# A change to a kernel

A Trainium2 kernel in raw Bass. Each change is traced through the code before it is run; then its result is given, and at the end why.

## The inputs

From the reference program:

~~~python
D_MODEL = 1024
BATCH = 1
SEQ = 256
DEPTH = 1
HEAD_DIM = 64
DIL_GROUPS = ((128, 1), (512, 4), (2048, 16))
DIL_HEADS = 4
DIL_WIDTH = len(DIL_GROUPS) * DIL_HEADS * HEAD_DIM
DIL_OUT = DIL_HEADS * HEAD_DIM
SWA_Q_HEADS = 16
SWA_KV_HEADS = 2
SWA_REP = SWA_Q_HEADS // SWA_KV_HEADS
SWA_WINDOW = 128
SWA_Q_WIDTH = SWA_Q_HEADS * HEAD_DIM
SWA_KV_WIDTH = SWA_KV_HEADS * HEAD_DIM
N_ALIBI_HEADS = SWA_Q_HEADS + len(DIL_GROUPS) * DIL_HEADS
ATTN_BLOCK = 128
SPLIT_SIZES = (DIL_WIDTH, DIL_WIDTH, DIL_WIDTH, SWA_Q_WIDTH, SWA_KV_WIDTH, SWA_KV_WIDTH, D_MODEL, D_MODEL)
SPLIT_POINTS = tuple(sum(SPLIT_SIZES[:i + 1]) for i in range(len(SPLIT_SIZES) - 1))
IN_COLS = sum(SPLIT_SIZES)
N_EXPERTS = 32
TOP_K = 4
D_FF = 1024
SWIGLU_LIMIT = 7.0
SWIGLU_ALPHA = 1.702
MOE_BLOCK = 128
LN_EPS = 1e-5
DEEPNORM_ALPHA = (2 * DEPTH) ** 0.25
DEEPNORM_BETA = (8 * DEPTH) ** -0.25
NEG_INF = -1e30
DEPTH_2 = 2
GRID_W = 64
CTX_LEN = 256
N_MIXERS = 2
CHUNK = 128
A_HEADS = 8
def setup_inputs(seed=0):
    out = dict(first_inputs(seed))
    for name, value in second_inputs(seed + 1).items():
        if name != "x":
            out[name + "_2"] = value
    return out
def setup_inputs(seed=0):
    import zlib
    import numpy as np
    out = dict(_drawn_inputs(seed))
    spreads = {}
    factors = {'sinks': 4.695,
     'b_gate': 6.561,
     'b_up': 8.0,
     'b_down': 4.538,
     'ctx_2': 4.363,
     'c_ctx_2': 5.753,
     'b_mod_2': 4.662,
     'a_norm_g_2': 27.799,
     'a_norm_b_2': 30.034,
     'a_b_s_2': 35.668,
     'b_w_gate_2': 4.322,
     'b_gate_bias_2': 8.0,
     'b_gn_g_2': 64.0}
    for name, (base, spread) in spreads.items():
        noise = np.random.default_rng([zlib.crc32(name.encode()), seed]).standard_normal(out[name].shape)
        drawn = base * np.exp(spread * noise) if base else spread * noise
        out[name] = __import__('jax').numpy.asarray(drawn.astype(out[name].dtype))
    for name, factor in factors.items():
        out[name] = (out[name] * factor).astype(out[name].dtype)
    return out
~~~

## The kernel

This version passes the check below. Parts that the changes do not touch are left out, as marked.

~~~python
from contextlib import ExitStack
import numpy as np
import concourse.bass as bass
from concourse import mybir
F32 = mybir.dt.float32
U32 = mybir.dt.uint32
I32 = mybir.dt.int32
ALU = mybir.AluOpType
ACT = mybir.ActivationFunctionType
AX = mybir.AxisListType
P = 128
D = 1024
KT = D // P
T = 256
TT = T // P
HD = 64
# ... lines 17 to 25 left out
NE, TOPK, SLOTS = 32, 4, 64
PASSES = T // SLOTS
PER_EXPERT = 6
LIMIT, SW_ALPHA = 7.0, 1.702
ALPHA2 = 4.0 ** 0.25
SHIFT1, SCALE1, GATE1, SHIFT2, SCALE2, GATE2 = range(6)
PH, PK, NKEY = 8, 16, 128
GH, DK, DV, RANK, TAU = 4, 128, 256, 16, 16.0
CH = 64
LOWEST = -3.0e38
SLOT = KT * 512
NSLOT = 6
class Marks:
    def __init__(self, nc, ctx):
        self.nc, self.ctx, self.sems, self.n, self.spare = nc, ctx, {}, {}, []
# ... lines 41 to 54 left out
    def up(self, ins, name, by=1):
# ... lines 56 to 58 left out
class Chain:
    def __init__(self, marks, eng, name):
        self.marks, self.eng, self.name = marks, eng, name
# ... lines 62 to 65 left out
class Banks:
    def __init__(self, marks):
        self.marks, self.used = marks, [0] * 8
    def plan(self, names, banks):
        table = {}
        for i, name in enumerate(names):
            bank = banks[i % len(banks)]
            table[name] = (bank, self.used[bank])
            self.used[bank] += 1
        return table
    def wait_free(self, pe, where):
        bank, nth = where
        if nth:
            pe.wait_ge(self.marks(f"bank_free{bank}"), nth)
    def fill(self, ins, where):
        ins.then_inc(self.marks(f"bank_full{where[0]}"), 1)
    def wait_full(self, eng, where):
        eng.wait_ge(self.marks(f"bank_full{where[0]}"), where[1] + 1)
    def free(self, ins, where):
        ins.then_inc(self.marks(f"bank_free{where[0]}"), 1)
    def free_chained(self, eng, ins, where):
        ins.then_inc(self.marks(f"bank_free{where[0]}"), 1)
        eng.wait_ge(self.marks(f"bank_free{where[0]}"), where[1] + 1)
class Ring:
    def __init__(self, marks, mem, chunks):
        self.marks, self.mem, self.chunks, self.sent = marks, mem, chunks, 0
        self.at = {}
        for n, (name, _, _) in enumerate(chunks):
            self.at.setdefault(name, n)
    def load(self, sp, end):
        for n in range(self.sent, min(end, len(self.chunks))):
            slot, nth = n % NSLOT, n // NSLOT
            _, src, size = self.chunks[n]
            if nth:
                sp.wait_ge(self.marks(f"chunk_used{slot}"), nth)
            sp.dma_start(self.mem[:, slot, 0:size], src).then_inc(self.marks(f"chunk_in{slot}"), 16)
        self.sent = max(self.sent, min(end, len(self.chunks)))
    def upto(self, name, count):
        return self.at[name] + count + NSLOT
    def wait(self, pe, name, i=0):
        n = self.at[name] + i
        pe.wait_ge(self.marks(f"chunk_in{n % NSLOT}"), 16 * (n // NSLOT + 1))
        return self.mem[:, n % NSLOT, :].rearrange("p (k j) -> p k j", k=KT)
    def used(self, ins, name, i=0):
        ins.then_inc(self.marks(f"chunk_used{(self.at[name] + i) % NSLOT}"), 1)
def products(nc, out, pairs):
    for i, (lhs, rhs) in enumerate(pairs):
        last = nc.tensor.matmul(out, lhs, rhs, start=i == 0, stop=i == len(pairs) - 1)
    return last
class Memory:
    def __init__(self, nc, ctx):
        def sb(name, shape, dtype=F32):
            return ctx.enter_context(nc.sbuf_tensor("sb_" + name, shape, dtype))
        self.ring = sb("ring", [P, NSLOT, SLOT])
        self.arena = sb("arena", [P, 16384])
        self.H = sb("H", [P, 4, D])
        self.X = sb("X", [P, 4, D])
        self.consts = sb("consts", [P, CONST_COLS])
        self.idx = sb("idx", [P, 2 * PK], U32)[:, :]
        self.wts = sb("wts", [P, 4 * PK])
        self.diag = [sb(f"diag{i}", [P, P])[:, :] for i in range(4)]
        self.cur_idx = sb("cur_idx", [P, 2 * PK], U32)
        self.dots = sb("dots", [P, PK])
        self.act = sb("act", [P, PK])
        self.stats = sb("stats", [P, 64])
        self.count = sb("count", [1, 2], I32)
        self.norms, self.rows_sent = 0, 0
        self.ps = ctx.enter_context(nc.psum_tensor("ps", [P, 8, 512], F32))
# ... lines 134 to 136 left out
    def part(self, start, *dims):
        size = int(np.prod(dims))
# ... lines 139 to 166 left out
    for block, (at, nk) in enumerate(((0, 128), (128, 256))):
# ... lines 168 to 173 left out
def attention(nc, d, m, M, banks, ring):
# ... lines 175 to 180 left out
    rows = m.H[:, :, :].rearrange("p a b -> p (a b)")
    xT = rows[:, 0:2048].rearrange("p (k t) -> p k t", k=KT)
    sc = rows[:, 2048:2048 + 2 * 772].rearrange("p (u c) -> p u c", u=2)
# ... lines 184 to 199 left out
    stage = rows[:, 0:1024].rearrange("p (a b) -> p a b", a=2)
    n_mod = 2 * 6 * D // (4 * 512)
    assert len(units) == 4 * n_mod
    mods = banks.plan([("mod", i) for i in range(n_mod)], [7])
    gm = banks.plan([("m", i) for i in range(KT)], [0, 1, 2, 3])
    gx = banks.plan([("x", i) for i in range(4)], [4, 5, 6, 7])
    with nc.Block() as block:
# ... lines 207 to 217 left out
        def _(sp):
# ... lines 219 to 222 left out
            sp.dma_start(sinks, d["sinks"].to_broadcast([P, 16])).then_inc(M("dist_in"), 16)
# ... lines 224 to 228 left out
        def _(pe):
# ... lines 230 to 233 left out
            for n in range(10):
# ... lines 235 to 241 left out
                if n % 2:
                    pe.wait_ge(M(f"bank_full{where[0]}"), where[1] + 1)
                    pe.sem_inc(M(f"chunk_used{(ring.at['w_in'] + n // 2) % NSLOT}"), 1)
# ... lines 245 to 248 left out
            for i in range(4):
# ... lines 250 to 258 left out
                if t:
                    pe.wait_ge(M(f"bank_full{where[0]}"), where[1] + 1)
                    pe.sem_inc(M(f"chunk_used{(ring.at['w_in'] + 5 + piece) % NSLOT}"), 1)
            for n in range(8):
# ... lines 263 to 269 left out
                if n % 2:
                    pe.wait_ge(M(f"bank_full{where[0]}"), where[1] + 1)
                    pe.sem_inc(M(f"chunk_used{(ring.at['w_in'] + 7 + n // 2) % NSLOT}"), 1)
            def scores(u):
# ... lines 274 to 278 left out
                for g in range(blocks(units[u])[0]):
                    if kind == "dil":
                        rows_ = slice((h % 2) * HD, (h % 2) * HD + HD)
                        qt, kt = Q_A + 2 * g + h // 2, K_A + 2 * g + h // 2
                    else:
                        rows_ = slice(g * HD, (g + 1) * HD)
# ... lines 285 to 289 left out
            def modulation(u):
# ... lines 291 to 303 left out
                if quarter == 3:
                    banks.fill(last, where)
                    pe.wait_ge(M(f"bank_full{where[0]}"), where[1] + 1)
                    pe.sem_inc(M(f"chunk_used{(ring.at['w_mod'] + u) % NSLOT}"), 1)
# ... lines 308 to 316 left out
            for u, unit in enumerate(units):
# ... lines 318 to 336 left out
                for g in range(n_seg):
                    for kb in range(nb):
                        i = g * nb + kb
                        if kind == "dil":
                            rows_ = slice((h % 2) * HD, (h % 2) * HD + HD)
                            col, start, stop = g * 256 + h * HD, i == 0, i == n_seg * nb - 1
                        else:
                            rows_ = slice(g * HD, (g + 1) * HD)
# ... lines 345 to 351 left out
            for i in range(KT):
# ... lines 353 to 361 left out
                if j == 3:
                    pe.wait_ge(M(f"bank_full{where[0]}"), where[1] + 1)
                    pe.sem_inc(M(f"chunk_used{(ring.at['w_proj_b'] + i // 4) % NSLOT}"), 1)
                    if i == KT - 1:
                        pe.sem_inc(M(f"chunk_used{ring.at['w_proj_a'] % NSLOT}"), 1)
            pe.wait_ge(M("merged_ready"), KT)
            for i in range(4):
# ... lines 369 to 374 left out
                if t:
                    pe.wait_ge(M(f"bank_full{where[0]}"), where[1] + 1)
                    pe.sem_inc(M(f"chunk_used{(ring.at['w_out'] + half) % NSLOT}"), 1)
        @block.scalar
        def _(act):
# ... lines 380 to 425 left out
            def mod_out(i):
# ... lines 427 to 430 left out
                for g in range(4):
                    which = (4 * (i % (n_mod // 2)) + g) // 2
                    rows_ = slice(32 * g, 32 * g + 2)
# ... lines 434 to 436 left out
                act.wait_ge(M(f"bank_free{where[0]}"), where[1] + 1)
# ... lines 438 to 447 left out
        def _(dve):
            step = Chain(M, dve, "dve_step")
            dve.wait_ge(M("dist_in"), 32)
            def biased(u):
# ... lines 452 to 459 left out
                for g in range(n_seg):
                    if kind == "dil":
                        kindd, slope, col, src = 1 + g, SLOPES[16 + 4 * g + h], g * nk, g * nk
                    else:
                        kindd, slope, col, src = 0, SLOPES[8 * g + h], g * (nk + 1), g * 512
                        nc.vector.tensor_copy(sc[:, u % 2, col + nk:col + nk + 1], sinks[:, 8 * g + h:8 * g + h + 1]).then_inc(M("sink_set"), 1)
# ... lines 466 to 487 left out
            def out_of(u):
# ... lines 489 to 491 left out
                if kind == "dil":
                    rows_, tile = slice((h % 2) * HD, (h % 2) * HD + HD), h // 2
                else:
                    rows_, tile = slice(0, P), 2 + h
# ... lines 496 to 508 left out
            for i in range(KT):
                where = gm["m", i]
                banks.wait_full(dve, where)
                ins = nc.vector.tensor_tensor(tmp, m.ps[:, where[0], :].rearrange("p (a b) -> p a b", a=2), both[:, :, i, :], ALU.mult)
# ... lines 513 to 516 left out
            for i in range(4):
# ... lines 518 to 521 left out
                ins = nc.vector.scalar_tensor_tensor(out=part, in0=part, scalar=ALPHA1, in1=m.ps[:, where[0], :], op0=ALU.mult, op1=ALU.add)
# ... lines 523 to 527 left out
def norm_dve(nc, dve, step, m, M, x, n, out=None):
# ... lines 529 to 544 left out
def load_rows(sp, M, m, sources, places=None):
    for i, src in enumerate(sources):
        sp.dma_start(places[i] if places else row(m, i), src.to_broadcast([P, D])).then_inc(M("rows_in"), 16)
    m.rows_sent += 16 * len(sources)
# ... lines 549 to 551 left out
class Experts:
    def __init__(self, m):
        self.yT = m.part(0, KT, T)
        self.router = m.part(4096, KT, NE)
        self.router_b = m.part(4352, NE)
        self.logits = m.part(4384, TT, NE)
        self.gates = m.part(4448, TT, NE)
        self.chosen = m.part(4512, TT, NE)
        self.place = m.part(4576, TT, NE + 1)
        self.onehot = m.part(4672, NE)
        self.top = m.part(4704, TT, 8)
        self.top_i = m.part(4720, TT, 8)
        self.top_at = m.arena[:, 4736:4744].bitcast(U32)
        self.exp = m.part(4752, 8)
        self.gatesT = m.part(4800, T)
        self.total = m.part(5056, NE + 2)
        self.b_gate = m.part(5120, D)
        self.b_up = m.part(6144, D)
        self.b_down = m.part(7168, D)
        self.pick = m.part(8192, TT, SLOTS)
        self.weigh = m.part(8320, TT, P)
        self.weighT = m.part(8576, T)
        self.xe = m.part(8832, KT, SLOTS)
        self.g = m.part(9344, 512)
        self.sig = m.part(9856, 512)
        self.u = m.part(10368, 512)
        self.h = m.part(10880, 512)
        self.hT = m.part(2048, 4, 2, SLOTS)
        self.ye = m.part(2560, 512)
        self.select = m.part(3072, SLOTS)
def route(nc, d, m, M, banks, ring):
# ... lines 583 to 587 left out
    with nc.Block() as block:
# ... lines 589 to 632 left out
        def _(act):
# ... lines 634 to 643 left out
            for t in range(TT):
                act.wait_ge(M("top_ready"), t + 1)
                nc.scalar.activation(x.exp[:, 0:TOPK], x.exp[:, 0:TOPK], ACT.Exp).then_inc(M("top_exp"), 1)
        @block.vector
        def _(dve):
# ... lines 649 to 656 left out
            for t in range(TT):
# ... lines 658 to 660 left out
                top = x.top[:, t, :]
# ... lines 662 to 681 left out
            for t in range(TT):
                where = small["place", t]
                banks.wait_full(dve, where)
                ins = nc.vector.tensor_tensor(x.place[:, t, 0:NE], m.ps[:, where[0], 0:NE], x.chosen[:, t, :], ALU.mult)
# ... lines 686 to 695 left out
def moe(nc, d, m, M, banks, ring):
    x = Experts(m)
    ch0 = ring.at["moe"]
    slot = [(ch0 + c) % NSLOT for c in range(PER_EXPERT)]
# ... lines 700 to 708 left out
    def at(p, e, base=0):
# ... lines 710 to 714 left out
    def picked(p, e, base=0):
# ... lines 716 to 721 left out
    with nc.Block() as block:
# ... lines 723 to 745 left out
        def _(pe):
# ... lines 747 to 758 left out
            def scatter():
                for n in range(2):
                    rows = slice(n * SLOTS, (n + 1) * SLOTS)
# ... lines 762 to 821 left out
        def _(act):
            def xe_out(p, count):
                act.wait_ge(M(name("gather_done", p)), count)
                nc.scalar.activation(x.xe.rearrange("p a b -> p (a b)"), m.ps[:, 7, :], ACT.Copy).then_inc(M(name("xe_ready", p)), 1)
            def one_pass(p):
                primed(act, p, "weighT_ready", "ye_ready")
                xe_out(p, picked(p, 0, 1))
                with act.Fori(0, NE) as e:
                    act.wait_ge(M(name("g_ready", p)), at(p, e, 1))
                    nc.scalar.activation(x.sig, x.g, ACT.Sigmoid, scale=SW_ALPHA).then_inc(M(name("sig_ready", p)), 1)
                    xe_out(p, picked(p, e, 2))
                    act.wait_ge(M(name("h_turned", p)), at(p, e, 1))
                    nc.scalar.activation(x.hT.rearrange("p a b c -> p (a b c)"), m.ps[:, 6, :], ACT.Copy).then_inc(M(name("hT_ready", p)), 1)
                    act.wait_ge(M(name("added", p)), at(p, e, 2))
                    act.wait_ge(M(name("weigh_turned", p)), at(p, e, 2))
                    nc.scalar.activation(x.weighT, m.ps[:, 4, 0:T], ACT.Copy).then_inc(M(name("weighT_ready", p)), 1)
                    act.wait_ge(M(used_base[5] if p == 0 else "more_used5"), e + nth[5] + 1 if p == 0 else at(p, e, 2))
                    nc.scalar.activation(x.ye, m.ps[:, 6, :], ACT.Copy).then_inc(M(name("ye_ready", p)), 1)
# ... lines 840 to 844 left out
        def _(dve):
# ... lines 846 to 861 left out
            def one_pass(p):
                if p:
# ... lines 864 to 868 left out
                    nc.vector.tensor_scalar(x.place, x.place, -float(SLOTS), None, ALU.add).then_inc(M("shifted_more"), 1)
# ... lines 870 to 901 left out
def mod_row(d, layer, stream, which):
    return d["mod"][layer, stream:stream + 1, which * D:(which + 1) * D]
def modulate(nc, d, m, M, banks, ring, layer, scale, shift, tiles):
    hT = m.part(0, KT, tiles * P)
    plan = banks.plan([(t, n) for t in range(tiles) for n in range(2)], list(range(8)))
    base = M.n.get("h_ready_now", 0)
    with nc.Block() as block:
# ... lines 909 to 916 stand in the diff
            dve.wait_ge(M("rows_in"), m.rows_sent)
            for t in range(tiles):
                modulate_tile(nc, step, m, t, row(m, 2 * (t // 2)), row(m, 2 * (t // 2) + 1))
        @block.tensor
        def _(pe):
            for t in range(tiles):
                turn_h(nc, pe, m, M, banks, plan, t, base + t + 1)
        @block.scalar
        def _(act):
            for t in range(tiles):
                hT_out(nc, act, m, banks, plan, hT, t)
def residual_tile(nc, dve, step, m, M, banks, sums, t, n, gate, g, b):
# ... lines 929 to 931 left out
    for half in range(2):
        where = sums[t, half]
        cols = slice(half * 512, (half + 1) * 512)
        ins = nc.vector.tensor_tensor(tmp[:, cols], m.ps[:, where[0], :], gate[:, cols], ALU.mult)
        banks.free_chained(dve, ins, where)
    step(nc.vector.scalar_tensor_tensor(out=X, in0=X, scalar=ALPHA2, in1=tmp, op0=ALU.mult, op1=ALU.add))
# ... lines 938 to 940 left out
def modulate_tile(nc, step, m, t, scale, shift):
    step(nc.vector.tensor_tensor(m.H[:, t, :], m.X[:, t, :], scale, ALU.mult))
    step(nc.vector.tensor_tensor(m.H[:, t, :], m.H[:, t, :], shift, ALU.add), "h_ready_now")
def turn_h(nc, pe, m, M, banks, plan, t, count):
    pe.wait_ge(M("h_ready_now"), count)
    for n in range(2):
        where = plan[t, n]
        banks.wait_free(pe, where)
        for k in range(4):
            last = nc.tensor.transpose(m.ps[:, where[0], k * P:(k + 1) * P],
                                       m.H[:, t, (4 * n + k) * P:(4 * n + k + 1) * P], m.const("ident"))
        banks.fill(last, where)
def hT_out(nc, act, m, banks, plan, hT, t):
    for n in range(2):
        where = plan[t, n]
        banks.wait_full(act, where)
        banks.free(nc.scalar.activation(hT[:, 4 * n:4 * n + 4, t * P:(t + 1) * P],
                                        m.ps[:, where[0], :].rearrange("p (k c) -> p k c", k=4), ACT.Copy), where)
def chunk_mlp(nc, d, m, M, banks, ring):
    tiles = 4
    hT = m.part(0, KT, tiles * P)
# ... lines 962 to 968 left out
    ends = [m.part(8192 + i * D, D) for i in range(4)]
    mods = [m.part(12288 + i * D, D) for i in range(4)]
    new_hT = m.part(4096, KT, tiles * P)
    norm_rows = m.rows_sent + 32
    base = M.n.get("h_ready_now", 0)
# ... lines 974 to 978 left out
    with nc.Block() as block:
# ... lines 980 to 989 left out
        def _(pe):
            for n in range(4):
# ... lines 992 to 998 left out
                pe.sem_inc(M(f"chunk_used{(ring.at['a_w_in'] + n) % NSLOT}"), 1)
            pe.wait_ge(M("mlp_in"), 32)
            for t in range(tiles):
                pe.wait_ge(M("v_normed"), t + 1)
                for n in range(2):
                    where = mixed[t, n]
                    banks.wait_free(pe, where)
                    for k in range(4):
                        head = 4 * n + k
# ... lines 1008 to 1029 left out
            for n in range(2):
                pe.wait_ge(M(f"bank_full{sums[tiles - 1, n][0]}"), sums[tiles - 1, n][1] + 1)
                pe.sem_inc(M(f"chunk_used{(ring.at['a_w_out'] + n) % NSLOT}"), 1)
# ... lines 1033 to 1065 left out
        def _(dve):
# ... lines 1067 to 1075 left out
            for t in range(tiles):
                dve.wait_ge(M("z_ready"), 3 * tiles + t + 1)
                for n in range(2):
# ... lines 1079 to 1082 left out
                    ins = nc.vector.tensor_tensor(tmp[:, half].rearrange("p (h c) -> p h c", h=4),
                                                  m.ps[:, where[0], :].rearrange("p (h c) -> p h c", h=4), bias, ALU.add)
                    banks.free_chained(dve, ins, where)
                step(nc.vector.tensor_tensor(u[:, t, :], u[:, t, :], tmp, ALU.mult), "gated_ready")
            dve.wait_ge(M("rows_in"), m.rows_sent)
            for t in range(tiles):
                residual_tile(nc, dve, step, m, M, banks, sums, t, n0 + tiles + t + 1, ends[t // 2], ends[2], ends[3])
# ... lines 1090 to 1108 stand in the diff
        @block.sync
        def _(sp):
            sp.dma_start(keys, d["keys"][layer]).then_inc(M("keys_in"), 16)
# ... lines 1112 to 1117 stand in the diff
                where = q["q", h]
                banks.wait_free(pe, where)
                j = h % 4
                last = products(nc, m.ps[:, where[0], 0:tok], [(w[:, k, j * P:(j + 1) * P], hT[:, k, :]) for k in range(KT)])
                banks.fill(last, where)
# ... lines 1123 to 1167 stand in the diff
        self.best_at = part(4 * PK).bitcast(U32).rearrange("p (r k) -> p r k", r=4)
        self.best_i = part(4 * PK).rearrange("p (r k) -> p r k", r=4)
        self.sums = part(2 * PK * PK)
        self.sums_rest = part(2 * PK * PK).rearrange("p (h k) -> p h k", h=2)
        self.top = part(2 * PK).rearrange("p (h k) -> p h k", h=2)
        self.top_at = part(2 * PK).bitcast(U32).rearrange("p (h k) -> p h k", h=2)
        self.part_at = part(2 * PK).bitcast(U32)
        self.parts = part(4 * PK).rearrange("p (n k) -> p n k", n=2)
# ... lines 1176 to 1181 stand in the diff
            self.n += 1
        self.dve.wait_ge(self.M("search_step"), self.total(self.n))
    def stage(self, n, scores_at, exp_count):
        v = self.nc.vector
# ... lines 1186 to 1192 stand in the diff
            self.each([v.max_index(best_at[:, r, 0:8], best[:, r, 0:8], s[:, r, :]) for r in range(4)])
        elif n == 3:
            self.each([v.match_replace(out=rest[:, r, :], in_to_replace=best[:, r, 0:8], in_values=s[:, r, :], imm_value=LOWEST)
                       for r in range(4)])
        elif n == 4:
            self.each([v.max(best[:, r, 8:16], rest[:, r, :]) for r in range(4)])
        elif n == 5:
            self.each([v.max_index(best_at[:, r, 8:16], best[:, r, 8:16], rest[:, r, :]) for r in range(4)])
        elif n == 6:
            four = best.rearrange("p (a h) k -> p a h k", a=2)
            first = four[:, 0, :, :].rearrange("p h (k o) -> p h k o", o=1).to_broadcast([P, 2, PK, PK])
# ... lines 1204 to 1221 left out
        elif n in (14, 15):
            half, rows_ = n - 14, 2 * PK
# ... lines 1224 to 1231 left out
        elif n == 16:
            z3 = self.z.rearrange("p (a h o) -> p a h o", a=2, o=1)
            self.each([v.tensor_copy(self.z[:, 0:2], top[:, :, 0])])
            v.tensor_tensor(top, top, z3[:, 0, :, :].to_broadcast([P, 2, PK]), ALU.subtract).then_inc(self.M("peer_top"), 1)
        elif n == 17:
            self.dve.wait_ge(self.M("peer_exp"), exp_count)
# ... lines 1238 to 1243 left out
        elif n == 19:
            self.each([v.scalar_tensor_tensor(out=self.m.idx, in0=self.found[:, 0, :], scalar=float(NKEY), in1=self.found[:, 1, :],
                                              op0=ALU.mult, op1=ALU.add)])
SEARCH_END = 19
SEARCH_STEPS = 1 + 4 * 5 + 2 + 2 * 5 + 4 + 6 + 1 + 2 + 1 + 1
BUFS, LOT = 8, 4
def peer(nc, d, m, M, banks, layer, tiles, first, out_dram=None):
# ... lines 1251 to 1257 stand in the diff
    cur = [m.cur_idx[:, 0:PK], m.cur_idx[:, PK:2 * PK]]
    sums = banks.plan([(t, n) for t in range(tiles) for n in range(2)], list(range(2 * tiles)))
    pairs = PH // 2
    slots = PH * PK
    with nc.Block() as block:
# ... lines 1263 to 1268 stand in the diff
                    sp.wait_ge(M("x_done"), x_base + t + 1)
                    sp.dma_start(view[:, t, :], m.X[:, t, :]).then_inc(M("stored"), 16)
                sp.wait_ge(M("stored"), 16 * tiles)
        @block.gpsimd
        def _(pool):
            for t in range(tiles):
                with pool.Fori(0, pairs) as i:
                    for hh in range(2):
                        done = i * 2 * PK + ((first + t) * slots + hh * PK)
                        pool.wait_ge(M("idx_ready"), i * 2 + ((first + t) * PH + layer + hh + 1))
                        for lot in range(PK // LOT):
                            for table, bufs, free, arrived in ((d[f"u{layer}"], u_buf, "u_free", "u_in"),
                                                               (d[f"v{layer}"], v_buf, "v_free", "v_in")):
                                for j in range(LOT):
                                    k = lot * LOT + j
                                    b = k % BUFS
                                    pool.wait_ge(M(free), done + k + 1)
# ... lines 1286 to 1289 left out
        def _(dve):
            def arrivals(t, i, hh, k):
                return 16 * (((first + t) * slots + hh * PK + k) // BUFS + 1) + i * (16 * 2 * PK // BUFS)
# ... lines 1293 to 1301 stand in the diff
            dve.wait_ge(M("rows_in"), m.rows_sent)
# ... lines 1303 to 1314 stand in the diff
                        for k in range(PK):
                            b = k % BUFS
                            dve.wait_ge(M(f"u_in{b}"), arrivals(t, i, hh, k))
# ... lines 1318 to 1329 left out
                            if k == LOT - 1:
                                dve.wait_ge(M("v_free"), i * 2 * PK + ((first + t) * slots + hh * PK + BUFS))
                                nc.vector.tensor_copy(cur[1 - hh], m.idx[:, (1 - hh) * PK:(2 - hh) * PK]).then_inc(M("idx_ready"), 1)
                    dve.wait_ge(M("act_ready"), i * (2 * PK // LOT) + ((first + t + 1) * slots // LOT - (pairs - 1) * 2 * PK // LOT))
                    nc.vector.tensor_copy(m.wts[:, 0:2 * PK], m.wts[:, 2 * PK:4 * PK]).then_inc(M("wts_moved"), 1)
                    dve.wait_ge(M("wts_moved"), i + (done + 1))
            finish(tiles - 1)
# ... lines 1337 to 1347 stand in the diff
                with act.Fori(0, pairs) as i:
                    for hh in range(2):
                        if hh == 1:
                            search_exp(i + (searched + t * PAIRS + 2))
                        for k in range(PK):
                            n = (first + t) * slots + hh * PK + k
# ... lines 1354 to 1359 left out
                            nc.scalar.activation(m.diag[k % 4], m.const("ident"), ACT.Copy, scale=m.act[:, k:k + 1]).then_inc(M("diag_ready"), 1)
# ... lines 1361 to 1384 left out
def gla(nc, d, m, M, banks, ring):
    tiles = 4
    hT = m.part(0, KT, tiles * P)
# ... lines 1388 to 1394 left out
    H = m.H[:, :, :].rearrange("p a b -> p (a b)")
    qT = H[:, 0:1024].rearrange("p (h t) -> p h t", h=GH)
    kT = H[:, 1024:2048].rearrange("p (h t) -> p h t", h=GH)
    glT = H[:, 2048:3072].rearrange("p (j t) -> p j t", j=2)
    gn = H[:, 3072:4096]
# ... lines 1400 to 1410 left out
    assert [(ring.at["b_w_in"] + n) % NSLOT for n in (4, 5)] == [4, 5]
    n0 = m.norms
    m.norms += TT * GH + TT
    new_hT = m.part(4096, KT, T)
    ends = [m.part(8192 + i * D, D) for i in range(4)] + [m.part(2048, D)]
    base = M.n.get("h_ready_now", 0)
# ... lines 1417 to 1422 stand in the diff
    early_ab = m.part(15360, 2, 512)
    cums = banks.plan([("b", j, i) for j in range(2) for i in range(2)], [6, 7])
    sufs = banks.plan([("e", t, j) for t in range(tiles) for j in range(2)] + ["decay"], [6, 7])
    atts = banks.plan([("att", h) for h in range(GH)], [2, 3])
    outs = banks.plan([("o", h) for h in range(GH)], [0, 1])
# ... lines 1428 to 1430 left out
    for h in range(GH):
        for s in range(7):
            for j in range(2):
                kv[h, s, j] = banks.plan(["x"], [4 + 2 * j + steps[j][s][1]])["x"]
    turned = banks.plan([(t, n) for t in range(TT) for n in range(2)], [4, 5, 6, 7])
    sums = banks.plan([(t, n) for t in range(TT) for n in range(2)], [0, 1, 2, 3])
    back = banks.plan([(t, n) for t in range(TT) for n in range(2)], [4, 5, 6, 7])
    with nc.Block() as block:
        @block.sync
# ... lines 1440 to 1452 stand in the diff
                banks.fill(products(nc, m.ps[0:RANK, where[0], :], [(w_gl[:, c, j * RANK:(j + 1) * RANK], hT[:, c, :]) for c in range(KT)]), where)
            for n, job in enumerate(jobs):
                kind, chunk, i = job
# ... lines 1456 to 1463 left out
                w = ring.wait(pe, "b_w_in", chunk)
# ... lines 1465 to 1474 left out
                if n + 1 == len(jobs) or jobs[n + 1][1] != chunk:
                    pe.wait_ge(M(f"bank_full{where[0]}"), where[1] + 1)
                    pe.sem_inc(M(f"chunk_used{(ring.at['b_w_in'] + chunk) % NSLOT}"), 1)
# ... lines 1478 to 1494 left out
                    banks.fill(nc.tensor.matmul(m.ps[:, where[0], :], m.const(("after", "before")[j]), g[:, t, j, :], start=True, stop=True), where)
# ... lines 1496 to 1504 left out
            def scores(h):
# ... lines 1506 to 1516 left out
            for h in range(GH):
# ... lines 1518 to 1527 left out
                for s in range(8):
                    for j in range(2):
                        t, c = steps[j][s]
                        rows_ = slice(c * CH, (c + 1) * CH)
# ... lines 1532 to 1556 left out
            for t in range(TT):
                for n in range(2):
# ... lines 1559 to 1561 left out
                    banks.fill(last, where)
            for n in range(2):
                pe.wait_ge(M(f"bank_full{sums[TT - 1, n][0]}"), sums[TT - 1, n][1] + 1)
                pe.sem_inc(M(f"chunk_used{(ring.at['b_w_out'] + n) % NSLOT}"), 1)
            for t in range(TT):
# ... lines 1567 to 1572 stand in the diff
                banks.wait_full(act, where)
                banks.free_chained(act, nc.scalar.activation(glT[0:RANK, j, :], m.ps[0:RANK, where[0], :], ACT.Copy), where)
                act.sem_inc(M("glT_ready"), 1)
            for n, job in enumerate(jobs):
                kind, chunk, i = job
                if n % 2 == 0 and n // 2 < len(gate_jobs):
                    act.wait_ge(M("abs_ready"), n // 2 + 1)
                    a = early_ab[:, n // 2 % 2, :]
                    nc.scalar.activation(a, a, ACT.Exp, scale=-1.0).then_inc(M("act_step"), 1)
# ... lines 1582 to 1588 left out
                func, scale = ACT.Copy, 1.0
# ... lines 1590 to 1595 left out
                else:
                    dst = (kT if kind == "kT" else qT)[:, 2 * i:2 * i + 2, :].rearrange("p a b -> p (a b)")
                    scale = 1.0 if kind == "kT" else DK ** -0.5
# ... lines 1599 to 1640 left out
                norm_act(nc, act, m, M, n0 + TT * GH + t + 1)
            for t in range(TT):
                hT_out(nc, act, m, banks, back, new_hT, t)
# ... lines 1644 to 1649 stand in the diff
                banks.wait_full(dve, where)
                z = m.ps[:, where[0], :]
                step(nc.vector.tensor_copy(low, z))
                a = early_ab[:, n % 2, :]
                ins = nc.vector.scalar_tensor_tensor(out=a, in0=z, scalar=-1.0, in1=low, op0=ALU.mult, op1=ALU.max)
# ... lines 1655 to 1669 left out
            def masked(h):
# ... lines 1671 to 1676 left out
                for j in range(2):
                    part = a[:, j * T:(j + 1) * T].rearrange("p (t i) -> p t i", t=TT)
                    mask = m.const(("fwd", "bwd")[j]).rearrange("p (o i) -> p o i", o=1).to_broadcast([P, TT, P])
                    ins = nc.vector.tensor_tensor(part, part, mask, ALU.mult)
# ... lines 1681 to 1685 left out
            for h in range(GH):
                if h + 1 < GH:
                    masked(h + 1)
                for s in range(7):
                    for j in range(2):
# ... lines 1691 to 1700 left out
                        else:
                            col = (j * GH + h) * 8 + 2 * t + c
                            ins = nc.vector.scalar_tensor_tensor(out=new, in0=S[:, j, (s - 1) % 2, :], scalar=decay[:, col:col + 1], in1=kv_,
# ... lines 1704 to 1706 left out
                where = outs["o", h]
                banks.wait_full(dve, where)
                for t in range(TT):
# ... lines 1710 to 1716 stand in the diff
            dve.wait_ge(M("rows_in"), m.rows_sent)
            for t in range(TT):
                residual_tile(nc, dve, step, m, M, banks, sums, t, n0 + TT * GH + t + 1, ends[0], ends[1], ends[2])
                modulate_tile(nc, step, m, t, ends[3], ends[4])
LASTING = ("bank_", "chunk_", "dve_step", "rows_in", "variance_ready", "std_ready", "consts_in")
def program(nc, d, out):
    with ExitStack() as ctx:
        m = Memory(nc, ctx)
        d = dict(d, mod=nc.dram_tensor("mod_rows", [2, 2, 6 * D], F32, kind="Internal").ap())
        M = Marks(nc, ctx)
        banks = Banks(M)
# ... lines 1728 to 1739 left out
        ring = Ring(M, m.ring, chunks)
        attention(nc, d, m, M, banks, ring)
        route(nc,d,m,M,banks,ring)
        moe(nc,d,m,M,banks,ring)
        M.retire(LASTING)
        modulate(nc, d, m, M, banks, ring, 0, SCALE1, SHIFT1, 4)
# ... lines 1746 to 1752 stand in the diff
def chunked(w):
    lead = w.shape[:-2]
    n = w.shape[-1] // 512
# ... lines 1756 to 1821 left out
~~~

## The check

Each version is built for the chip and then run in the instruction-level simulator with its race detector on. The run must end, and the outputs must be finite and agree with the reference within bounds. A version can fail by a data race, a semaphore race, a deadlock, NaN or inf, wrong values, a read of memory that it has not written, or a refusal by the build. The simulator fills memory that was never written with NaN and refuses most reads of bytes that still belong to an earlier tile. The race detector takes semaphore waits and drains, with what follows from them, as order. Queue order serves between TensorE's matmuls and transposes, except in the row-tile case below; on another engine it does not order a compute instruction's write after an earlier compute instruction's read, whatever the distance. It also counts as data races, when nothing orders them, two engines on one PSUM bank and 32-partition quadrant, reads included; two matmuls from different row tiles of one tiling mode into one bank and quadrant; and two Pool instructions in which different Q7 cores both read or both write the same 16 partitions, the cores being counted from each operand's start partition. A wait on an engine's compute instruction covers its earlier compute instructions. Most reads of SBUF or PSUM bytes last written under another tensor's name are refused, padding included.

## Change 1, to the kernel above

~~~diff
--- before.py
+++ after.py
@@ -909,8 +909,6 @@
         @block.sync
         def _(sp):
             load_rows(sp, M, m, [mod_row(d, layer, s, w) for s in range(tiles // 2) for w in (scale, shift)])
-            if (layer, scale) == (1, SCALE1):
-                ring.load(sp, ring.at["b_w_in"] + NSLOT)
         @block.vector
         def _(dve):
             step = Chain(M, dve, "dve_step")
@@ -1090,19 +1088,29 @@
                 modulate_tile(nc, step, m, t, mods[2 * (t // 2)], mods[2 * (t // 2) + 1])
 PAIRS = PH // 2
 SCORES = 4 * NKEY
-FREE_SLOTS = 4
-def peer_rows(m):
-    return [m.ring[:, NSLOT - FREE_SLOTS, i * D:(i + 1) * D] for i in range(4)]
-def pair_scores(m):
-    return m.ring[:, NSLOT - FREE_SLOTS + 1:, :].rearrange("p a b -> p (a b)")
+FREE_SLOTS = 5
+class PeerPlace:
+    def __init__(self, m, layer):
+        slot = lambda n: m.ring[:, n, :]
+        tiles = 4 if layer == 0 else 2
+        self.ends = [slot(1)[:, i * D:(i + 1) * D] for i in range(4)]
+        first, scratch = (3, 2) if layer == 0 else (4, 0)
+        size = (tiles * PAIRS + 1) * SCORES
+        self.scores = m.ring[:, first:NSLOT, :].rearrange("p a b -> p (a b)")[:, 0:size]
+        self.scratch = slot(scratch)
+        if layer == 0:
+            self.mods = [slot(5)[:, SCORES + i * D:SCORES + (i + 1) * D] for i in range(3)] + [slot(2)[:, SLOT - D:SLOT]]
 def scores(nc, d, m, M, banks, ring, layer, tiles):
     tok = tiles * P
     hT = m.part(4096, KT, tok)
     qT = m.part(0, PH, tok)
     keys = m.part(8192, NKEY)
-    out = pair_scores(m)
+    place = PeerPlace(m, layer)
+    out = place.scores
+    searched = (0, 4)[layer] * PAIRS + layer
     q = banks.plan([("q", h) for h in range(PH)], [0, 1, 2, 3])
     groups = [(t, p, i) for t in range(tiles) for i in range(2) for p in range(2)]
+    early, late = groups[:2], groups[2:]
     sc = banks.plan(groups, [4, 5, 6, 7])
     L = f"_{layer}"
     with nc.Block() as block:
@@ -1112,6 +1120,14 @@
             ring.load(sp, ring.at[f"w_q{layer}"] + 2 + NSLOT - FREE_SLOTS)
         @block.tensor
         def _(pe):
+            def score(t, p, i):
+                where = sc[t, p, i]
+                banks.wait_free(pe, where)
+                rows_ = slice(p * HD, (p + 1) * HD)
+                for k in range(4):
+                    last = nc.tensor.matmul(m.ps[:, where[0], k * P:(k + 1) * P], qT[rows_, 4 * i + k, t * P:(t + 1) * P],
+                                            keys[rows_, :], start=True, stop=True)
+                banks.fill(last, where)
             for h in range(PH):
                 if h % 4 == 0:
                     w = ring.wait(pe, f"w_q{layer}", h // 4)
@@ -1123,45 +1139,56 @@
                 if j == 3:
                     pe.wait_ge(M(f"bank_full{where[0]}"), where[1] + 1)
                     pe.sem_inc(M(f"chunk_used{(ring.at[f'w_q{layer}'] + h // 4) % NSLOT}"), 1)
-            pe.wait_ge(M("keys_in"), 16 * (layer + 1))
-            for t, p, i in groups:
-                if t == 0:
-                    pe.wait_ge(M("qT_ready" + L), 4 * i + 4)
-                where = sc[t, p, i]
-                banks.wait_free(pe, where)
-                rows_ = slice(p * HD, (p + 1) * HD)
-                for k in range(4):
-                    last = nc.tensor.matmul(m.ps[:, where[0], k * P:(k + 1) * P], qT[rows_, 4 * i + k, t * P:(t + 1) * P],
-                                            keys[rows_, :], start=True, stop=True)
-                banks.fill(last, where)
+                if h == 4:
+                    pe.wait_ge(M("qT_ready" + L), 4)
+                    pe.wait_ge(M("keys_in"), 16 * (layer + 1))
+                    for group in early:
+                        score(*group)
+            pe.wait_ge(M("qT_ready" + L), PH)
+            for group in late:
+                score(*group)
         @block.scalar
         def _(act):
+            by_pair = out[:, 0:tiles * PAIRS * SCORES].rearrange("p (i a k) -> p i a k", a=2, k=SCORES // 2)
+            top = Search(nc, None, m, M, None, place).top
+            def score_out(t, p, i):
+                where = sc[t, p, i]
+                banks.wait_full(act, where)
+                pair = t * PAIRS + 2 * i
+                banks.free(nc.scalar.activation(by_pair[:, pair:pair + 2, p, :], m.ps[:, where[0], :].rearrange("p (i k) -> p i k", i=2),
+                                                ACT.Copy), where)
             for h in range(PH):
                 where = q["q", h]
                 banks.wait_full(act, where)
                 banks.free_chained(act, nc.scalar.activation(qT[:, h, :], m.ps[:, where[0], 0:tok], ACT.Copy), where)
                 act.sem_inc(M("qT_ready" + L), 1)
-            by_pair = out[:, 0:tiles * PAIRS * SCORES].rearrange("p (i a k) -> p i a k", a=2, k=SCORES // 2)
-            for t, p, i in groups:
-                where = sc[t, p, i]
-                banks.wait_full(act, where)
-                pair = t * PAIRS + 2 * i
-                banks.free(nc.scalar.activation(by_pair[:, pair:pair + 2, p, :], m.ps[:, where[0], :].rearrange("p (i k) -> p i k", i=2),
-                                                ACT.Copy), where)
+                if h == 4:
+                    for group in early:
+                        score_out(*group)
+            for group in late:
+                score_out(*group)
+            act.wait_ge(M("peer_top"), searched + 1)
+            nc.scalar.activation(top, top, ACT.Exp).then_inc(M("peer_exp"), 1)
         @block.vector
         def _(dve):
+            for group in early:
+                where = sc[group]
+                dve.wait_ge(M(f"bank_free{where[0]}"), where[1] + 1)
+            head = Search(nc, dve, m, M, lambda n: searched * SEARCH_STEPS + n, place)
+            for n in range(SEARCH_END + 1):
+                head.stage(n, slice(0, SCORES), searched + 1)
+            dve.wait_ge(M("qT_ready" + L), PH)
             at = tiles * PAIRS * SCORES
-            dve.wait_ge(M("qT_ready" + L), PH)
             nc.vector.memset(out[:, at:at + SCORES], 0.0).then_inc(M("list_ended"), 1)
             dve.wait_ge(M("list_ended"), layer + 1)
 class Search:
-    def __init__(self, nc, dve, m, M, total):
-        self.nc, self.dve, self.m, self.M, self.n, self.total = nc, dve, m, M, 0, total
-        at = (4 * PAIRS + 1) * SCORES
+    def __init__(self, nc, dve, m, M, total, place):
+        self.nc, self.dve, self.m, self.M, self.n, self.total, self.place = nc, dve, m, M, 0, total, place
+        at = 0
         def part(size):
             nonlocal at
             at += size
-            return pair_scores(m)[:, at - size:at]
+            return place.scratch[:, at - size:at]
         self.s = part(SCORES).rearrange("p (r k) -> p r k", r=4)
         self.rest = part(SCORES).rearrange("p (r k) -> p r k", r=4)
         self.best = part(4 * PK).rearrange("p (r k) -> p r k", r=4)
@@ -1176,6 +1203,7 @@
         self.found = part(4 * PK).rearrange("p (n k) -> p n k", n=2)
         self.hit = part(2 * PK * PK)
         self.z = part(4)
+        assert at <= SLOT - D
     def each(self, instructions):
         for ins in instructions:
             ins.then_inc(self.M("search_step"), 1)
@@ -1186,7 +1214,7 @@
         s, rest, best, best_at, top, top_at = self.s, self.rest, self.best, self.best_at, self.top, self.top_at
         sums = self.sums.rearrange("p (h k) -> p h k", h=2)
         if n == 0:
-            self.each([v.tensor_copy(s.rearrange("p r k -> p (r k)"), pair_scores(self.m)[:, scores_at])])
+            self.each([v.tensor_copy(s.rearrange("p r k -> p (r k)"), self.place.scores[:, scores_at])])
         elif n == 1:
             self.each([v.max(best[:, r, 0:8], s[:, r, :]) for r in range(4)])
         elif n == 2:
@@ -1251,7 +1279,8 @@
     n0 = m.norms
     m.norms += tiles
     streams = tiles // 2
-    rows = peer_rows(m)
+    place = PeerPlace(m, layer)
+    rows = place.ends
     x_base = M.n.get("x_done", 0)
     u_buf = [m.part(b * D, D) for b in range(BUFS)]
     v_buf = [m.part((BUFS + b) * D, D) for b in range(BUFS)]
@@ -1263,6 +1292,8 @@
         @block.sync
         def _(sp):
             load_rows(sp, M, m, residual_rows(d, layer, 1, GATE2, streams), rows)
+            if layer == 0:
+                load_rows(sp, M, m, [mod_row(d, 1, s, w) for s in range(2) for w in (SCALE1, SHIFT1)], place.mods)
             if out_dram is not None:
                 view = out_dram.rearrange("a (t p) c -> p (a t) c", p=P)
                 for t in range(tiles):
@@ -1293,9 +1324,6 @@
             if first == 0:
                 dve.sem_inc(M("u_free"), BUFS)
             searched = first * PAIRS + layer
-            head = Search(nc, dve, m, M, lambda n: searched * SEARCH_STEPS + n)
-            for n in range(SEARCH_END + 1):
-                head.stage(n, slice(0, SCORES), searched + 1)
             nc.vector.tensor_copy(m.wts[:, 0:2 * PK], m.wts[:, 2 * PK:4 * PK]).then_inc(M("wts_moved"), 1)
             nc.vector.tensor_copy(cur[0], m.idx[:, 0:PK]).then_inc(M("idx_ready"), 1)
             dve.wait_ge(M("wts_moved"), searched + 1)
@@ -1303,12 +1331,14 @@
             step = Chain(M, dve, "dve_step")
             def finish(t):
                 residual_tile(nc, dve, step, m, M, banks, sums, t, n0 + t + 1, rows[t // 2], rows[streams], rows[streams + 1])
+                if layer == 0:
+                    modulate_tile(nc, step, m, t, place.mods[2 * (t // 2)], place.mods[2 * (t // 2) + 1])
             for t in range(tiles):
                 if t:
                     finish(t - 1)
                 with dve.Fori(0, pairs) as i:
                     done = searched + t * PAIRS + 1
-                    following = Search(nc, dve, m, M, lambda n: i * SEARCH_STEPS + (done * SEARCH_STEPS + n))
+                    following = Search(nc, dve, m, M, lambda n: i * SEARCH_STEPS + (done * SEARCH_STEPS + n), place)
                     def stage(n):
                         following.stage(n, bass.ds(i * SCORES + (t * PAIRS + 1) * SCORES, SCORES), i + (done + 1))
                     for hh in range(2):
@@ -1337,11 +1367,10 @@
         @block.scalar
         def _(act):
             searched = first * PAIRS + layer
-            top = Search(nc, None, m, M, None).top
+            top = Search(nc, None, m, M, None, place).top
             def search_exp(count):
                 act.wait_ge(M("peer_top"), count)
                 nc.scalar.activation(top, top, ACT.Exp).then_inc(M("peer_exp"), 1)
-            search_exp(searched + 1)
             for t in range(tiles):
                 if t:
                     norm_act(nc, act, m, M, n0 + t)
@@ -1417,6 +1446,7 @@
     jobs = [("k", 0, t) for t in range(tiles)] + [("kT", 0, i) for i in range(2)]
     jobs += [("v", 1 + n, t) for n in range(2) for t in range(tiles)] + [("qT", 3, i) for i in range(2)]
     jobs += [("r", 4 + n, t) for n in range(2) for t in range(TT)]
+    hs = banks.plan([(t, n) for t in range(tiles) for n in range(2)], [4, 5, 6, 7])
     proj = banks.plan([("gl", j) for j in range(2)] + jobs, [0, 1, 2, 3])
     gate_jobs = [(t, j) for t in range(tiles) for j in range(2)]
     zs = banks.plan([("z", t, j) for t, j in gate_jobs], [4, 5])
@@ -1440,13 +1470,20 @@
         def _(sp):
             sp.dma_start(w_gl, d["b_w_gl"]).then_inc(M("gla_in"), 16)
             sp.dma_start(w_gate[0:RANK + 1, :, :], d["b_w_gate"]).then_inc(M("gla_in"), 16)
-            sp.dma_start(gn, d["b_gn_g"].to_broadcast([P, D])).then_inc(M("gla_in"), 16)
+            ring.load(sp, ring.at["b_w_in"] + NSLOT)
+            banks.wait_full(sp, hs[3, 1])
+            sp.dma_start(gn, d["b_gn_g"].to_broadcast([P, D])).then_inc(M("gn_in"), 16)
             ring.load(sp, ring.at["b_w_out"] + 2 + NSLOT)
             sp.wait_ge(M("y_gla"), 1)
             load_rows(sp, M, m, residual_rows(d, 1, 0, GATE1, 1) + [mod_row(d, 1, 0, w) for w in (SCALE2, SHIFT2)], ends)
         @block.tensor
         def _(pe):
-            pe.wait_ge(M("gla_in"), 48)
+            for t in range(tiles):
+                turn_h(nc, pe, m, M, banks, hs, t, base)
+            pe.wait_ge(M("gla_in"), 32)
+            for t in range(tiles):
+                for n in range(2):
+                    pe.wait_ge(M(f"bank_free{hs[t, n][0]}"), hs[t, n][1] + 1)
             for j in range(2):
                 where = proj["gl", j]
                 banks.wait_free(pe, where)
@@ -1567,6 +1604,8 @@
                 turn_h(nc, pe, m, M, banks, back, t, base + t + 1)
         @block.scalar
         def _(act):
+            for t in range(tiles):
+                hT_out(nc, act, m, banks, hs, hT, t)
             act.wait_ge(M("glT_ones"), 1)
             for j in range(2):
                 where = proj["gl", j]
@@ -1644,6 +1683,7 @@
         @block.vector
         def _(dve):
             step = Chain(M, dve, "dve_step")
+            banks.wait_full(dve, hs[2, 1])
             step(nc.vector.memset(glT[0:RANK + 1, :, :], 1.0), "glT_ones")
             for n, (t, j) in enumerate([(t, j) for t in range(tiles) for j in range(2)]):
                 where = zs["z", t, j]
@@ -1710,7 +1750,7 @@
                     norm_dve(nc, dve, step, m, M, m.ps[:, where[0], t * DV:(t + 1) * DV], n0 + TT * h + t + 1,
                              out=o[:, t, h * DV:(h + 1) * DV])
                 banks.free_chained(dve, nc.vector.memset(m.stats[:, 40:41], 0.0), where)
-            dve.wait_ge(M("gla_in"), 48)
+            dve.wait_ge(M("gn_in"), 16)
             for t in range(TT):
                 step(nc.vector.tensor_tensor(o[:, t, :], o[:, t, :], gn, ALU.mult))
                 step(nc.vector.tensor_tensor(o[:, t, :], o[:, t, :], r[:, t, :], ALU.mult), "y_gla")
@@ -1746,7 +1786,6 @@
         chunk_mlp(nc, d, m, M, banks, ring)
         scores(nc, d, m, M, banks, ring, 0, 4)
         peer(nc, d, m, M, banks, 0, 4, 0)
-        modulate(nc, d, m, M, banks, ring, 1, SCALE1, SHIFT1, 4)
         gla(nc, d, m, M, banks, ring)
         scores(nc, d, m, M, banks, ring, 1, 2)
         peer(nc, d, m, M, banks, 1, 2, 4, out)
~~~

### Trace

1. The hunks, in order.
- `modulate` loses its prefetch of `b_w_in`.
- `FREE_SLOTS` goes from 4 to 5. `PeerPlace` sets out `ends`, `scores`, `scratch` and `mods` in the ring slots.
- `scores`: groups split into `early` and `late`; `score`/`score_out` are issued after h == 4; the first search (`head`) and its exp move here (search_step, peer_top, peer_exp).
- `Search` takes `place` and asserts its size.
- `peer`: rows come from `place.ends`; four `mods` rows are loaded; `finish` calls `modulate_tile` in layer 0; head and its `search_exp` are removed.
- `gla`: new plan `hs` on banks 4-7, with turns on PE and copies on ACT. `gn` gets its own semaphore `gn_in`, `gla_in` falls to 32, and waits guard `glT` and `gn`.
- `program`: the layer-1 `modulate` call is removed.

2. Ring slots. The assert puts `b_w_in` 4 and 5 in slots 4 and 5, so `b_w_in` 0 is in slot 0. With the order w_q0, b_w_in, b_w_out, w_q1 that the loads imply, w_q0 is in 4, 5, b_w_out in 0, 1 and w_q1 in 2, 3. Layer 0 loads to `at + 2 + 6 - 5` = at + 3, which adds only `b_w_in` 0 in slot 0, leaving 1 to 5 free after w_q0. The `chunk_mlp` loads are left out; an earlier load past that point cannot be seen.

3. Does anything overlap inside the slots? In layer 0, ends are slot 1 (4 x 1024 = 4096) and scratch is slot 2. Scores are (16+1)*512 = 8704 columns: slots 3, 4 and 512 of slot 5. Mods take slot 5 from 512 to 3584, and slot 2 from 3072 to 4096. Scratch adds up to 5*512 + 5*64 + 3*32 + 4 = 2980, and the assert allows 3072. In layer 1, scores are (8+1)*512 = 4608: slot 4 and 512 of slot 5; scratch is slot 0 and ends slot 1. The pieces are disjoint, and all keep the ring tensor's name.

4. Is w_q overwritten while PE reads it? In layer 0 the early groups (0,0,0) and (0,1,0) write pairs 0 and 1, columns 0 to 1023, in slot 3. The late groups reach slot 4 only from pair 8, after `bank_full` of matmuls issued behind all q products; the Trainium skill's TensorE page states that matmuls complete in program order. The memset at column 8192 (slot 5) follows `dve.wait_ge(M("qT_ready" + L), PH)`, hence the last q product. In layer 1, w_q1 is in slots 2, 3 and none of these writes goes there. That closes.

5. PE and ACT order in `scores`. PE issues h0..h4, with h4 on bank 0 waiting for h0's free; it then waits qT_ready >= 4 and keys_in, fills banks 4 and 5, and goes on with h5..h7. ACT copies h0..h4, then drains banks 4, 5, then copies h5..h7. PE's late wait is qT_ready 8. Neither waits on something behind itself. Early i = 0 uses heads 0..3 only, which ACT has completed, since `free_chained` waits before `sem_inc`.

6. Row tiles: p = 0 uses rows 0-63 and p = 1 rows 64-127. The bank follows index mod 4, so p = 0 always takes banks 4 or 6 and p = 1 takes 5 or 7. Different row tiles never share a bank here, and the full-row q products use banks 0-3.

7. Head search. DVE waits `bank_free4` and `bank_free5` at the early groups' counts. Those increments ride on the ACT copies, so pair 0's both halves are written. Stage 16 raises peer_top to searched + 1; ACT meets that after its late copies, which need only PE; stage 17 then gets peer_exp. No cycle. `searched` is 0 and (4*4)+1 = 17, the same as `first * PAIRS + layer` in `peer`. The removed `search_exp(searched + 1)` is matched by the new one, and in `peer` the first following exp asks searched + 2. Search steps continue at `done * SEARCH_STEPS` with done = searched + 1. `m.idx` and `m.wts` are then read after the block boundary.

8. Dynamic slice: last trip t = 3, i = 3 reads columns (3 + 13)*512 = 8192 to 8704, within 8704 and zeroed by the memset. Layer 1's last is (3 + 5)*512 = 4096 to 4608, also zeroed. Closed.

9. Mods in `peer`: four rows s0 scale, s0 shift, s1 scale, s1 shift, indexed 2*(t//2). `rows_sent` is raised in the sync body before the vector body takes it, so the wait covers them. `finish(t - 1)` runs between the loops and writes H tile t-1 after that tile's DVE dots. Calls for t = 0..3 make four `h_ready_now` steps. The temporary in `residual_tile` is left out; `chunk_mlp` pairs the same two calls per tile and needs earlier H tiles kept for turning.

10. `gla` start. `base` is taken after `peer` was traced, so it counts those four steps; `turn_h(..., base)` is met. hs: tiles 0 and 2 on banks 4, 5; tiles 1 and 3 on 6, 7. PE for tile 2 waits for ACT's free of tile 0; ACT begins with `hT_out`. PE then waits the free count of each of the eight entries before its first read of hT. `zs`, `cums` and the rest are planned after `hs`, so the bank counts follow execution order as printed.

11. H is reused by qT, kT (tiles 0, 1), glT (2048-3071, tile 2) and gn (3072-4095, tile 3). Could a write beat a transpose? The glT memset waits bank_full of hs[2,1], bank 5's second fill; gn's DMA waits hs[3,1], bank 7's second; qT and kT are written from projections that PE issues after all turns. Each is ordered.

12. gn moves to `gn_in` 16, and DVE waits on it. The two remaining `gla_in` increments give 32, PE's wait. The SP order is w_gl, w_gate, b_w_in, wait, gn, b_w_out. The b_w_in loads need uses already signalled before this block, so SP does not stall on them before gn.

13. Weighing: no printed line shows an unordered access, an unmet count or an overlap. The riskiest new access is the glT memset and gn DMA over H while PE turns it, closed by `banks.wait_full(dve, hs[2, 1])` and `banks.wait_full(sp, hs[3, 1])`. The remaining doubt is the hidden loads in `chunk_mlp`, which could already place a chunk in slot 1. The forecast is that the version passes.

Verdict before the run: it passes the check (chance of passing: 82 in 100).

### Result

The version passed the check.

## Why change 1 passed

A near version failed with a semaphore race:

~~~text
SemaphoreRace: SP (I-9458) increments semaphore 169:more_in4 from 32 to 48 and is not ordered after PE (I-9524)'s wait for it >= 32, which can be met by SP (I-9445) (incremented it to 16), SP (I-9446) (incremented it to 32) and also by SP (I-9446) (incremented it to 32) and this update: on hardware the wait may pass after either.
~~~

From that version to this one:

~~~diff
--- before.py
+++ after.py
@@ -1473,5 +1473,5 @@
             ring.load(sp, ring.at["b_w_in"] + NSLOT)
             banks.wait_full(sp, hs[3, 1])
-            sp.dma_start(gn, d["b_gn_g"].to_broadcast([P, D])).then_inc(M("gla_in"), 16)
+            sp.dma_start(gn, d["b_gn_g"].to_broadcast([P, D])).then_inc(M("gn_in"), 16)
             ring.load(sp, ring.at["b_w_out"] + 2 + NSLOT)
             sp.wait_ge(M("y_gla"), 1)
@@ -1751,5 +1751,5 @@
                              out=o[:, t, h * DV:(h + 1) * DV])
                 banks.free_chained(dve, nc.vector.memset(m.stats[:, 40:41], 0.0), where)
-            dve.wait_ge(M("gla_in"), 48)
+            dve.wait_ge(M("gn_in"), 16)
             for t in range(TT):
                 step(nc.vector.tensor_tensor(o[:, t, :], o[:, t, :], gn, ALU.mult))
~~~

The place where the near version broke was the `gn` load in `gla`. `gn` lies in columns 3072 to 4095 of `H`, which PE is still transposing, so its DMA must start late, behind `banks.wait_full(sp, hs[3, 1])`. PE meanwhile needs only the two weight loads and waits `pe.wait_ge(M("gla_in"), 32)`.

In the near version the late load still incremented `gla_in`. The message shows it: 169, printed as `more_in4`, is brought to 16 by I-9445 and to 32 by I-9446, PE waits for >= 32, and SP's I-9458 raises it from 32 to 48 without being ordered after that wait. The semaphore is `gla_in`: the values 16, 32 and 48 match, and only the two `gla_in` lines differ between the failing version and the passing one. That it prints as `more_in4` because a retired semaphore is reused is likely; the lines of `Marks` that would show it are left out. The full fill of `hs[3, 1]` comes from PE instructions before the wait, so it orders nothing after it, and SP waits for neither weight load's increment before it issues the `gn` load.

The rule is the checker's: an increment that a `>=` wait did not count, and that could meet it in place of a counted one, must be ordered after that wait or after the increments that the wait counted. The Trainium skill's DMA page gives the hardware reason: a DMA's 16 partial increments land separately, so two in flight on one semaphore can satisfy a wait early.

Here `.then_inc(M("gn_in"), 16)` and `dve.wait_ge(M("gn_in"), 16)` leave `gla_in` with exactly two increments, ending at 32.

The trace in hindsight. Step 12 decided it: "The two remaining `gla_in` increments give 32, PE's wait", with `gn` on its own semaphore. It counted this without naming the race that a third increment would cause, and step 13 ranked the writes over `H` as riskiest instead.

Recounted: scratch 5*512 + 5*64 + 3*32 + 4 = 2980, under 3072; scores 17*512 = 8704 and 9*512 = 4608.

Steps 2 and 13 rested on the left-out loads of `chunk_mlp`, step 2 also on an inferred chunk order, and step 9 on the unprinted temporary of `residual_tile`. The pass settles these doubts for the simulated run; the chip is not run.

To carry over. When one load of a group sharing a semaphore is moved behind a later event and the first waiter's count is lowered, check that the late load no longer increments that semaphore, unless its increment is ordered after the lowered wait or after the increments which that wait counts.
